# A change to a kernel

A Trainium2 kernel in Tile. Each change is traced through the code before it is run; then its result is given, and at the end why.

## The reference

~~~python
import jax, jax.numpy as jnp
from jax import lax
import numpy as np
D_MODEL = 1024
BATCH = 1
SEQ = 1024
DEPTH = 1
N_HEADS = 8
HEAD_DIM = 64
ATTN_WIDTH = N_HEADS * HEAD_DIM
IDX_HEADS = 8
IDX_DIM = 64
TOPK_MAX = 256
Q_BLOCK = 64
POOL_WIDTH = D_MODEL - ATTN_WIDTH
POOL_WINDOWS = (2, 4, 8, 16)
N_POOL_GROUPS = len(POOL_WINDOWS)
POOL_GROUP_DIM = POOL_WIDTH // N_POOL_GROUPS
D_FF = -(-8 * D_MODEL // (3 * 256)) * 256
ROPE_THETA = 10000.0
LN_EPS = 1e-5
ALPHA = (2.0 * DEPTH) ** 0.25
BETA = (8.0 * DEPTH) ** -0.25
N_MOD = 6
IN_SPLITS = (ATTN_WIDTH, ATTN_WIDTH, ATTN_WIDTH, POOL_WIDTH,
             IDX_HEADS * IDX_DIM, IDX_DIM, IDX_HEADS)
W_IN_COLS = sum(IN_SPLITS)
kernel_name = "hymba_dsa_pool_deepnorm_adaln"
def layer_norm(x, g, b):
    xf = x.astype(jnp.float32)
    mu = jnp.mean(xf, axis=-1, keepdims=True)
    var = jnp.mean(jnp.square(xf - mu), axis=-1, keepdims=True)
    y = (xf - mu) * lax.rsqrt(var + LN_EPS)
    return (y * g.astype(jnp.float32) + b.astype(jnp.float32)).astype(x.dtype)
def rope(x, pos):
    d = x.shape[-1]
    inv_freq = ROPE_THETA ** (-jnp.arange(0, d, 2, dtype=jnp.float32) / d)
    ang = pos[:, None] * inv_freq[None, :]
    cos = jnp.cos(ang)[None, :, None, :]
    sin = jnp.sin(ang)[None, :, None, :]
    xf = x.astype(jnp.float32)
    x1, x2 = jnp.split(xf, 2, axis=-1)
    out = jnp.concatenate([x1 * cos - x2 * sin, x2 * cos + x1 * sin], axis=-1)
    return out.astype(x.dtype)
def dsa_sparse_attention(q, k, v, iq, ik, iw):
    B, S = q.shape[0], q.shape[1]
    k_sel = min(TOPK_MAX, S // 4)
    nblk = S // Q_BLOCK
    pos_k = jnp.arange(S)
    ik_f = ik.astype(jnp.float32)
    def to_blocks(a):
        return a.reshape((B, nblk, Q_BLOCK) + a.shape[2:]).swapaxes(0, 1)
    def one_block(args):
        qb, iqb, iwb, t0 = args
        pos_q = t0 + jnp.arange(Q_BLOCK)
        causal = pos_k[None, :] <= pos_q[:, None]
        logits = jnp.einsum('bqhd,bsd->bqhs', iqb.astype(jnp.float32), ik_f) * (IDX_DIM ** -0.5)
        w = iwb.astype(jnp.float32) * (IDX_HEADS ** -0.5)
        score = jnp.einsum('bqh,bqhs->bqs', w, jax.nn.relu(logits))
        score = jnp.where(causal[None], score, -jnp.inf)
        _, idx = lax.top_k(score, k_sel)
        kg = jax.vmap(lambda kb, ib: kb[ib])(k, idx)
        vg = jax.vmap(lambda vb, ib: vb[ib])(v, idx)
        valid = idx <= pos_q[None, :, None]
        s = jnp.einsum('bqhd,bqkhd->bhqk', qb.astype(jnp.float32),
                       kg.astype(jnp.float32)) * (HEAD_DIM ** -0.5)
        s = jnp.where(valid[:, None], s, -jnp.inf)
        p = jax.nn.softmax(s, axis=-1)
        o = jnp.einsum('bhqk,bqkhd->bqhd', p, vg.astype(jnp.float32))
        return o.astype(q.dtype)
    starts = jnp.arange(nblk, dtype=jnp.int32) * Q_BLOCK
    out = lax.map(one_block, (to_blocks(q), to_blocks(iq), to_blocks(iw), starts))
    return out.swapaxes(0, 1).reshape(B, S, N_HEADS * HEAD_DIM)
def causal_multiscale_pool(u):
    B, S = u.shape[0], u.shape[1]
    ug = u.reshape(B, S, N_POOL_GROUPS, POOL_GROUP_DIM).astype(jnp.float32)
    cs = jnp.concatenate([jnp.zeros((B, 1, N_POOL_GROUPS, POOL_GROUP_DIM), jnp.float32),
                          jnp.cumsum(ug, axis=1)], axis=1)
    t = jnp.arange(S)
    outs = []
    for g, win in enumerate(POOL_WINDOWS):
        start = jnp.maximum(t + 1 - win, 0)
        sums = cs[:, t + 1, g] - cs[:, start, g]
        cnt = (t + 1 - start).astype(jnp.float32)
        outs.append(sums / cnt[None, :, None])
    pooled = jnp.stack(outs, axis=2)
    return (pooled - ug).astype(u.dtype)
def hybrid_mixer(h, w_in, w_pool, pool_scale, w_o):
    B, S = h.shape[0], h.shape[1]
    proj = h @ w_in
    offs = list(np.cumsum(IN_SPLITS)[:-1])
    q, k, v, u, iq, ik, iw = jnp.split(proj, offs, axis=-1)
    pos = jnp.arange(S, dtype=jnp.float32)
    q = rope(q.reshape(B, S, N_HEADS, HEAD_DIM), pos)
    k = rope(k.reshape(B, S, N_HEADS, HEAD_DIM), pos)
    v = v.reshape(B, S, N_HEADS, HEAD_DIM)
    iq = rope(iq.reshape(B, S, IDX_HEADS, IDX_DIM), pos)
    ik = rope(ik[:, :, None, :], pos)[:, :, 0, :]
    attn = dsa_sparse_attention(q, k, v, iq, ik, iw)
    pooled = causal_multiscale_pool(u)
    pool_out = jnp.einsum('bsgc,gcd->bsgd', pooled, w_pool).reshape(B, S, POOL_WIDTH) * pool_scale
    return jnp.concatenate([attn, pool_out], axis=-1) @ w_o
def swiglu(h, w_gate, w_up, w_down):
    return (jax.nn.silu(h @ w_gate) * (h @ w_up)) @ w_down
def setup_inputs(seed: int = 0) -> dict:
    key = jax.random.key(seed)
    ks = jax.random.split(key, 16)
    f32 = jnp.float32
    x = jax.random.normal(ks[0], (BATCH, SEQ, D_MODEL), f32)
    c = jax.random.normal(ks[1], (BATCH, D_MODEL), f32)
    w_mod = jax.random.normal(ks[2], (DEPTH, D_MODEL, N_MOD * D_MODEL), f32) * (0.5 * D_MODEL ** -0.5)
    b_mod = 0.02 * jax.random.normal(ks[3], (DEPTH, N_MOD * D_MODEL), f32)
    col_scale = np.concatenate([
        np.full(ATTN_WIDTH, 1.0), np.full(ATTN_WIDTH, 1.0),
        np.full(ATTN_WIDTH, BETA), np.full(POOL_WIDTH, BETA),
        np.full(IDX_HEADS * IDX_DIM, 1.0), np.full(IDX_DIM, 1.0), np.full(IDX_HEADS, 1.0)
    ]).astype(np.float32) * (D_MODEL ** -0.5)
    w_in = jax.random.normal(ks[4], (DEPTH, D_MODEL, W_IN_COLS), f32) * jnp.asarray(col_scale)
    w_pool = jax.random.normal(ks[5], (DEPTH, N_POOL_GROUPS, POOL_GROUP_DIM, POOL_GROUP_DIM), f32) * (POOL_GROUP_DIM ** -0.5)
    pool_scale = 1.0 + 0.1 * jax.random.normal(ks[6], (DEPTH, POOL_WIDTH), f32)
    w_o = jax.random.normal(ks[7], (DEPTH, D_MODEL, D_MODEL), f32) * (BETA * D_MODEL ** -0.5)
    ln1_g = 1.0 + 0.02 * jax.random.normal(ks[8], (DEPTH, D_MODEL), f32)
    ln1_b = 0.02 * jax.random.normal(ks[9], (DEPTH, D_MODEL), f32)
    w_gate = jax.random.normal(ks[10], (DEPTH, D_MODEL, D_FF), f32) * (D_MODEL ** -0.5)
    w_up = jax.random.normal(ks[11], (DEPTH, D_MODEL, D_FF), f32) * (BETA * D_MODEL ** -0.5)
    w_down = jax.random.normal(ks[12], (DEPTH, D_FF, D_MODEL), f32) * (BETA * D_FF ** -0.5)
    ln2_g = 1.0 + 0.02 * jax.random.normal(ks[13], (DEPTH, D_MODEL), f32)
    ln2_b = 0.02 * jax.random.normal(ks[14], (DEPTH, D_MODEL), f32)
    return {"x": x, "c": c, "w_mod": w_mod, "b_mod": b_mod, "w_in": w_in,
            "w_pool": w_pool, "pool_scale": pool_scale, "w_o": w_o,
            "ln1_g": ln1_g, "ln1_b": ln1_b, "w_gate": w_gate, "w_up": w_up,
            "w_down": w_down, "ln2_g": ln2_g, "ln2_b": ln2_b}
def reference(x, c, w_mod, b_mod, w_in, w_pool, pool_scale, w_o,
              ln1_g, ln1_b, w_gate, w_up, w_down, ln2_g, ln2_b):
    for l in range(DEPTH):
        mod = jax.nn.silu(c) @ w_mod[l] + b_mod[l]
        shift1, scale1, gate1, shift2, scale2, gate2 = [m[:, None, :] for m in jnp.split(mod, N_MOD, axis=-1)]
        h = x * (1.0 + scale1) + shift1
        mix = hybrid_mixer(h, w_in[l], w_pool[l], pool_scale[l], w_o[l])
        x = layer_norm(ALPHA * x + gate1 * mix, ln1_g[l], ln1_b[l])
        h = x * (1.0 + scale2) + shift2
        ffn = swiglu(h, w_gate[l], w_up[l], w_down[l])
        x = layer_norm(ALPHA * x + gate2 * ffn, ln2_g[l], ln2_b[l])
    return x
_drawn_inputs = setup_inputs
def setup_inputs(seed=0):
    import zlib
    import numpy as np
    out = dict(_drawn_inputs(seed))
    spreads = {}
    factors = {'b_mod': 8.0,
     'pool_scale': 8.0,
     'ln1_g': 8.841,
     'ln1_b': 8.357,
     'ln2_g': 7.54,
     'ln2_b': 7.87}
    for name, (base, spread) in spreads.items():
        noise = np.random.default_rng([zlib.crc32(name.encode()), seed]).standard_normal(out[name].shape)
        drawn = base * np.exp(spread * noise) if base else spread * noise
        out[name] = __import__('jax').numpy.asarray(drawn.astype(out[name].dtype))
    for name, factor in factors.items():
        out[name] = (out[name] * factor).astype(out[name].dtype)
    return out
~~~

## The kernel

This version passes the check below. Parts that the changes do not touch are left out, as marked.

~~~python
import math
from contextlib import ExitStack
import numpy as np
import concourse.bass as bass
import concourse.tile as tile
from concourse import mybir
from concourse.masks import make_identity
from concourse._compat import with_exitstack
F32 = mybir.dt.float32
F32R = mybir.dt.float32r
I32 = mybir.dt.int32
I16 = mybir.dt.int16
U16 = mybir.dt.uint16
BF16 = mybir.dt.bfloat16
AF = mybir.ActivationFunctionType
ALU = mybir.AluOpType
P = 128
S = 1024
D = 1024
NT = S // P
KT = D // P
NH = 8
HD = 64
TOPK = 256
FF = 2816
NFP = FF // P // 2
ALPHA = 2.0 ** 0.25
LN_EPS = 1e-5
WINDOWS = (2, 4, 8, 16)
BIG = 1.0e30
NEG = -3.0e38
NOT_TAKEN = -(2.0 ** 100)
TILES_A = [[4, 3], [2]]
TILES_V = [7, 6, 5]
PIN = "VAG"
W_POOL = (1, 3)
AHEAD = 2
AHEAD_SMALL = 2
NORM = 2
NORM_SMALL = 2
STEP_ORDER = "SPNT"
COPY_N = 4
COPY_V = (0,)
START_A = 5
MODS = (8, 2)
Q_AT = ((1, 0), (2, 0))
WARM = 66
SLACK = {"V": 0.3, "A": 0.4}
SYNC = 0.06
UPDATE = "G"
POOL_AT = 3
LEAD = 4
REGION_G = ((1, 2, 4, 5, 6), (1, 2, 4, 5, 6), (1, 2, 4, 6), (1, 2, 4, 6))
ACT_G = ("A11", "A22", "S2", "S3")
SUM_G = ("S2", "S3", "S4")
DOWN_AT = "gdgdgdggdgdgdd"
AFF_G = (7, 5, 3, 1)
LAST_V = 2
MID = ((3, 0), (3, 0.5), (3, 1), (2, 0), (2, 0.5), (2, 1), (1, 0), (0, 0))
def f_(ap):
    return ap.bitcast(F32)
class Times:
    GRAIN = 64
    def __init__(self):
        self.sbuf = [np.zeros(4096), np.full(4096, " "), np.zeros(4096), np.full(4096, " ")]
        self.psum, self.prev = {}, {}
        self.dma = 0.0
        self.fill = None
    def place(self, ap):
        if ap.name in self.prev or ap.name in self.psum:
            p = self.psum.setdefault(ap.name, [np.zeros(2), np.full(2, " "), np.zeros(2), np.full(2, " ")])
            o = ap.offset % 1024
            return p, slice(o // 512, (o + ap.shape[-1] - 1) // 512 + 1) if len(ap.shape) == 2 else slice(0, 2)
        rng = getattr(ap.tensor, "manual_sbuf_range", None)
# ... lines 75 to 87 left out
    def ready(self, q, outs, ins):
        t = 0.0
        for aps, kinds in ((outs, (0, 2)), (ins, (0,))):
            for ap in aps:
                if (p := self.place(ap)) is not None:
                    for k in kinds:
                        t = max(t, (p[0][k][p[1]] + SYNC * (p[0][k + 1][p[1]] != q)).max())
                    old = self.prev.get(ap.name)
                    if k == 2 and old in self.psum:
                        t = max(t, self.psum[old][2].max() + SYNC)
        return t
    def done(self, q, outs, ins, t):
        for aps, k in ((ins, 2), (outs, 0)):
            for ap in aps:
                if (p := self.place(ap)) is not None:
                    p[0][k][p[1]] = np.maximum(p[0][k][p[1]], t) if k else t
                    p[0][k + 1][p[1]] = q
class Queue:
    def __init__(self, tc, eng, name, pinned, times):
        self.tc, self.eng, self.name, self.pinned, self.times, self.t = tc, eng, name, pinned, times, 0.0
    def cost(self, op, out, k):
        n = 1
        for s_ in out.shape[1:]:
            n *= s_
        if self.name == "T":
            return 0.107 if op == "transpose" else max(n, 60) / 2400
        if self.name == "A":
            return max(0.19, 0.05 + n * 0.00088) + (0.09 if "accum_out" in k else 0)
        if self.name == "G":
            return 0.12 + n * {"tensor_tensor": 0.00225, "scalar_tensor_tensor": 0.0014}.get(op, 0.00125)
        if out.dtype in (BF16, I16, U16) and op in ("tensor_scalar", "tensor_tensor", "tensor_copy"):
            return 0.07 + n * (0.00065 if "accum_out" in k or op == "tensor_tensor" else 0.0003)
        return 0.07 + n * (0.00053 if op == "tensor_scalar" else 0.00106)
    def __getattr__(self, op):
        f = getattr(self.eng, op)
        def call(*a, **k):
# ... lines 124 to 135 left out
            if aps:
                at = max(self.t, tm.ready(self.name, outs, ins))
                self.t = at + self.cost(op, aps[0], k)
                tm.done(self.name, outs, ins, self.t)
            if self.name in self.pinned:
                self.tc.keep_in_program_order(ins_)
            return ins_
# ... lines 143 to 150 left out
):
    nc = tc.nc
    pinned, times = set(), Times()
    V, A, G, T, SP = (Queue(tc, e, n, pinned, times) for e, n in
                      ((nc.vector, "V"), (nc.scalar, "A"), (nc.gpsimd, "G"), (nc.tensor, "T"), (nc.sync, "S")))
    area, at = {}, (nc.sbuf_base + 31) // 32 * 32
    for nm_, words in (("H", 16384), ("K", 8192), ("V", 8192), ("W", 8192), ("X", 8640), ("C", 1280),
                       ("R", 3072), ("G", 1024), ("T", 2048)):
        area[nm_] = at
        at += 4 * words
    nc.alloc_sbuf_tensor("arena", [P, (at - nc.sbuf_base) // 4], F32)
    ps2 = ctx.enter_context(tc.tile_pool(name="ps2", bufs=2, space=bass.MemoryType.PSUM))
    ps1 = ctx.enter_context(tc.tile_pool(name="ps1", bufs=4, space=bass.MemoryType.PSUM))
    def buf(where, off, n, name, dt=F32):
        return nc.alloc_sbuf_tensor_at(f"{name}_{where}{off}", [P, n], dt, offset=area[where] + 4 * off).ap()
    n_ps = [0]
    ps_ring = {"ps1": [], "ps2": []}
    def ps_tile(pool, tag, n, depth, nm):
        n_ps[0] += 1
        t = pool.tile([P, n], F32, tag=tag, name=f"{nm}_{n_ps[0]}")
        ring = ps_ring[tag]
        times.prev[t[:, 0:n].name] = ring[-depth] if len(ring) >= depth else None
        ring.append(t[:, 0:n].name)
        return t
    def psA(nm="pa"):
        return ps_tile(ps1, "ps1", 512, 4, nm)
    def psB(nm="pb"):
        return ps_tile(ps2, "ps2", 1024, 2, nm)
    hT = [buf("H", k * 2048, 2048, "hT", F32R) for k in range(KT)]
    WS = [buf("W", k * 2048, 2048, "ws", F32R) for k in range(4)]
    RAW = [buf("R", i * 1024, 1024, "raw") for i in range(3)]
    GR = buf("G", 0, 1024, "gr")
    XS = buf("X", 0, 4224, "score")
    C = buf("C", 0, 768, "const")
    co = [0]
    def const(n):
        a = C[:, co[0] : co[0] + n]
        co[0] += n
        assert co[0] <= 768
        return a
# ... lines 191 to 210 left out
    def raw_slot():
        n_raw[0] += 1
        return RAW[(n_raw[0] - 1) % 3]
    def split(dst, raw, n, lo_eng=None):
        A.activation(dst[:, 0:n], raw, AF.Copy)
        (lo_eng or V).tensor_tensor(dst[:, n : 2 * n], raw, f_(dst[:, 0:n]), ALU.subtract)
    def load_w(dst, src, lo_eng=None):
        raw = raw_slot()
        SP.dma_start(raw, src)
        split(dst, raw, 1024, lo_eng)
    def hh(k, lo, t0, n):
        b = 1024 if lo else 0
        return hT[k][:, b + t0 : b + t0 + n]
    def ww(k, lo, c0, n):
        b = (1024 if lo else 0) + (k % 2) * 512
        return WS[k // 2][:, b + c0 : b + c0 + n]
    SPLITS = ((0, 0), (0, 1), (1, 0))
    def mm_k(ps, lhs, rhs, ks):
        for k in ks:
            for m, (a, b) in enumerate(SPLITS):
                T.matmul(ps, lhs(k, a), rhs(k, b), start=(k == 0 and m == 0), stop=(k == KT - 1 and m == 2))
# ... lines 232 to 250 left out
    def wikk(k, lo):
        b = (576 if lo else 0) + k * 72
        return wik[:, b : b + 72]
    def dot(wm, col):
        V.tensor_tensor_reduce(wm, wm, srow, 1.0, 0.0, ALU.mult, ALU.add, col)
# ... lines 256 to 291 left out
    V.tensor_tensor(silc, silc, ccol, ALU.mult)
    def rope(eng, dst, tmp, src, cosv, sinv):
        sv = src.rearrange("p n (two d) -> p n two d", two=2)
        tv = tmp.rearrange("p n (two d) -> p n two d", two=2)
        s4 = sinv.rearrange("p n (two d) -> p n two d", two=2)
        eng.tensor_tensor(tv, sv[:, :, ::-1, :], s4, ALU.mult)
        eng.tensor_tensor(dst, src, cosv, ALU.mult)
        eng.tensor_tensor(dst, dst, tmp, ALU.add)
    def bc(ap, n):
        return ap.unsqueeze(1).to_broadcast([P, n, 64])
    v3 = lambda ap: ap.rearrange("p (n d) -> p n d", d=64)
    def rope_tok(eng, raw, tmp, t):
        rope(eng, v3(raw), v3(tmp), v3(raw), bc(csv[:, t, 0, :], 8), bc(csv[:, t, 1, :], 8))
# ... lines 305 to 312 left out
    def rope_pool(t, pp):
        raw = rbr[:, (n_rb[0] % 3) * 512 : (n_rb[0] % 3) * 512 + 512]
        n_rb[0] += 1
        A.activation(raw, pp, AF.Copy)
        rope_tok(G, raw, ptmp, t)
        return raw
    def proj_pieces(t, w0=0):
        pp = psA("pj")
        def piece(k0):
            return lambda: mm_k(pp, lambda k, a: hh(k, a, t * P, P), lambda k, b: ww(k, b, 0, 512), [k0, k0 + 1])
        return pp, [piece(k0) for k0 in range(0, KT, 2)]
    q_spill = []
    raws = {}
    def q_evac(t, pp):
        q_spill.append((t, rope_pool(t, pp)))
    def q_flush(keep):
        while len(q_spill) > keep:
            t, raw = q_spill.pop(0)
            SP.dma_start(q_d[t], raw)
    def iq_take(i):
        A.activation(iqraw[:, (i - 2) * 512 : (i - 1) * 512], psq[i], AF.Copy)
    def iq_raw(i):
        return iqraw[:, (i - 2) * 512 : (i - 1) * 512]
# ... lines 336 to 338 left out
    MRING = [buf("T", 0, 1024, "modraw"), buf("T", 1024, 1024, "modraw"), buf("X", 6528, 1024, "modraw"),
             buf("V", 7168, 1024, "modraw")]
    n_m = [0]
    def mring():
        n_m[0] += 1
        return MRING[n_m[0] % 4]
    def gate_acc(row, acc, ring, ahead):
        slots = []
        def load(k):
            if k < KT:
                wm = ring()
                SP.dma_start(wm, wmg_in[row, k])
                slots.append(wm)
# ... lines 352 to 361 left out
    def kept(op, *a):
        own = "V" not in pinned
        pinned.add("V")
        getattr(V, op)(*a)
        if own:
            pinned.discard("V")
# ... lines 368 to 372 left out
        def load(u):
            if u < 16:
                SP.dma_start(ring[u % 3], wmc_in[u // 8, u % 8])
# ... lines 376 to 449 left out
    rrr = buf("K", 4096, 4096, "relu")
    def q_transpose(src):
        pt = psA("qT")
        for pr in range(4):
            T.transpose(pt[:, pr * P : (pr + 1) * P], src[:, pr * P : (pr + 1) * P], ident)
        return pt
    def q_operands(pt, qa, ql):
        pv = pt.rearrange("p (r t) -> p r t", t=P)
        qv = qa.rearrange("p (r e t) -> p r e t", e=2, t=P)
        A.activation(qv[0:64, :, 0, :], pv[0:64], AF.Copy)
        A.activation(qv[64:128, :, 1, :], pv[64:128], AF.Copy)
        A.activation(qv[64:128, :, 0, :], pv[0:64], AF.Copy)
        A.activation(qv[0:64, :, 1, :], pv[64:128], AF.Copy)
        lv = ql.rearrange("p (r t) -> p r t", t=P)
        V.tensor_tensor(lv[0:64], pv[0:64], f_(qv[0:64, :, 0, :]), ALU.subtract)
        V.tensor_tensor(lv[64:128], pv[64:128], f_(qv[64:128, :, 1, :]), ALU.subtract)
    def chunks(n):
        return [(c, min(512, n - c)) for c in range(0, n, 512)]
    def scores_pair(ps_e, ps_o, qa, ql, pr, kE, kO, n):
        for ps_, e, ks in ((ps_e, 0, kE), (ps_o, 1, kO)):
            for c0, w in chunks(n):
                T.matmul(ps_[:, c0 : c0 + w], qa[:, (2 * pr + e) * P : (2 * pr + e + 1) * P], ks[:, c0 : c0 + w],
                         start=True, stop=False)
        for c0, w in chunks(n):
            for ps_, e, ks in ((ps_e, 0, kE), (ps_o, 1, kO)):
                rows = slice(64 * e, 64 * e + 64)
                T.matmul(ps_[:, c0 : c0 + w], ql[rows, pr * P : (pr + 1) * P], ks[rows, c0 : c0 + w],
                         start=False, stop=True)
# ... lines 478 to 487 left out
    def iq_ops(i):
        return qa2[:, (i % 2) * 1024 : (i % 2) * 1024 + 1024], ql2[:, (i % 2) * 512 : (i % 2) * 512 + 512]
# ... lines 490 to 498 left out
    def score(i):
        return XS[:, s_off[i] : s_off[i] + P * (i + 1)]
# ... lines 501 to 504 left out
    def junkd(i):
        return junks.get(i, junk7)[:, 0 : P * (i + 1)]
# ... lines 507 to 515 left out
    def bisect(tiles, cols, on_act):
# ... lines 517 to 522 left out
        def trash(i):
            return (ja if on_act else junkd(i))[:, 0 : P * (i + 1)]
# ... lines 525 to 542 left out
        sum_w = sum(w_(i) for i in tiles)
        def search_v(bits, base, low):
            V.memset(cand, float(1 << (bits - 1)))
            for b in range(bits - 1, -1, -1):
                yield "V", 0.35 + 0.72 * sum_w
                for m, i in enumerate(tiles):
                    dt = U16 if low else I16
                    V.tensor_scalar(trash(i).bitcast(dt), kv[i].bitcast(dt), one(cand, m), one(base, m),
                                    ALU.is_ge, ALU.add, accum_out=one(cntc, m))
                V.tensor_scalar(pr, cntc, 0.0, float(1 << b), ALU.is_ge, ALU.mult)
                off = -float(1 << (b - 1)) if b > 0 else -1.0
                V.scalar_tensor_tensor(cand, pr, off, cand, ALU.add, ALU.add)
        def search_a(bits, low):
            V.memset(cand, 0.5 - float(1 << (bits - 1)))
            for b in range(bits - 1, -1, -1):
# ... lines 558 to 610 left out
    def open_stream(*a):
        pinned.update(PIN)
        b = bisect(*a)
        streams.append([T.t, next(b), b])
        times.fill = fill
    def start(st):
        return max(st[0], queues[st[1][0]].t)
    def advance(st):
        fill, times.fill = times.fill, None
        q = queues[st[1][0]]
        try:
            st[1] = next(st[2])
        except StopIteration:
            streams.remove(st)
        st[0] = q.t
        times.fill = fill
    def need(i):
        while i not in biased:
            advance(min(streams, key=start))
    def fill(q, until):
        while True:
            todo = [st for st in streams if (st[1][0] == q.name and start(st) + st[1][1] <= until + SLACK.get(q.name, 0.0))
                    or (st[1][0] == "G" and start(st) < until)]
            if not todo:
                return
            advance(min(todo, key=start))
    n_rr = [0]
    qt = [1, None, []]
    def q_piece():
        if not qt[2]:
            if qt[0] >= NT:
                return
            qt[1], qt[2] = proj_pieces(qt[0])
        qt[2].pop(0)()
        if not qt[2]:
            qpend.append((qt[0], qt[1]))
            qt[0] += 1
# ... lines 648 to 677 left out
        G.affine_select(dg, dg, pattern=[[-1, P]], compare_op=ALU.is_ge, fill=NEG, base=0, channel_multiplier=1)
# ... lines 679 to 682 left out
    PADW = 1040
    ub = [buf("V", i * PADW, PADW, "ub") for i in range(3)] + [buf("V", 7152, PADW, "ub")]
    phi, plo = buf("V", 3120, 1024, "phi", F32R), buf("V", 4144, 1024, "plo", F32R)
    KR = buf("K", 0, 8192, "kr", F32R)
    VF = [buf("V", q * 2048, 2048, "vf") for q in range(2)]
    kst = KR.rearrange("p (h s) -> p h s", s=S)
    vst = [v.rearrange("p (t h d) -> p t h d", h=NH, d=HD) for v in VF]
    def u_mm(g, c):
        pp = psA("u")
        mm_k(pp, lambda k, b: ww(k, b, g * P, P), lambda k, a: hh(k, a, c * 512, 512), range(KT))
        return pp
# ... lines 694 to 707 left out
    def u_split(g):
        cur, own = u_cur[g]
        V.scalar_tensor_tensor(cur[:, 16:PADW], cur[:, 16:PADW], 1.0 / WINDOWS[g], own[:, 16:PADW], ALU.mult, ALU.subtract)
        A.activation(phi, cur[:, 16:PADW], AF.Copy)
    def u_split2(g):
        cur, own = u_cur[g]
        V.tensor_tensor(plo, cur[:, 16:PADW], f_(phi), ALU.subtract)
    pouts = [buf("K", q * 1024, 1024, "pout") for q in range(2)]
    def u_pool(g):
        pout = pouts[g % 2]
        po = [psA("po"), psA("po")]
        for c in range(2):
            c0 = slice(c * 512, (c + 1) * 512)
            for n_, (wl, xs) in enumerate(((0, phi), (512, phi), (0, plo))):
                T.matmul(po[c], wps[:, wl + g * P : wl + (g + 1) * P], xs[:, c0], start=n_ == 0, stop=n_ == 2)
        for c in range(2):
            A.activation(pout[:, c * 512 : (c + 1) * 512], po[c], AF.Copy, scale=pscale[:, g : g + 1])
        SP.dma_start(pool_d[g], pout)
    def k_transpose(t, raw):
        pt = psA("kT")
        for pr in range(4):
            T.transpose(pt[:, pr * P : (pr + 1) * P], raw[:, pr * P : (pr + 1) * P], ident)
        pv = pt.rearrange("p (r t) -> p r t", t=P)
        kv = kst[:, :, t * P : (t + 1) * P].rearrange("p (r e) t -> p r e t", e=2)
        A.activation(kv[0:64, :, 0, :], pv[0:64], AF.Copy)
        A.activation(kv[64:128, :, 1, :], pv[64:128], AF.Copy)
        V.tensor_tensor(kv[64:128, :, 0, :], pv[0:64], f_(kv[0:64, :, 0, :]), ALU.subtract)
        V.tensor_tensor(kv[0:64, :, 1, :], pv[64:128], f_(kv[64:128, :, 1, :]), ALU.subtract)
    def v_take(t, pp):
        A.activation(vst[t // 4][:, t % 4], v3(pp), AF.Copy)
    def gate_fin(dst, acc, row, base):
        SP.dma_start(base, bg_in[row : row + 1, :].to_broadcast([P, 1024]))
        for c in range(2):
            pm = psA("gt")
            cc = slice(c * 512, (c + 1) * 512)
            T.matmul(pm, ones, acc[:, cc], start=True, stop=True)
            V.tensor_tensor(dst[:, cc], base[:, cc], pm, ALU.add)
    def w_loads(w_in):
        for kp in range(3):
            raws[kp] = raw_slot()
            SP.dma_start(raws[kp], w_in[kp])
        raws[3] = w_in
    def w_split(kp):
        split(WS[kp], raws[kp], 1024, G if kp in W_POOL else V)
        if kp == 0:
            raws[3], w_in = raw_slot(), raws[3]
            SP.dma_start(raws[3], w_in[3])
    late = {}
    def at_(slot, f):
        late.setdefault(slot, []).append(f)
# ... lines 758 to 771 left out
    def u_f(g, c):
        return lambda pp, ks: mm_k(pp, lambda k, b: ww(k, b, g * P, P), lambda k, a: hh(k, a, c * 512, 512), ks)
    def t_f(t):
        return lambda pp, ks: mm_k(pp, lambda k, a: hh(k, a, t * P, P), lambda k, b: ww(k, b, 0, 512), ks)
    def take(t, pp, slot):
        raw = rope_pool(t, pp)
        at_(slot, lambda: k_transpose(t, raw))
    groups = [("u", g, c) for g in (3, 2, 1, 0) for c in range(2)] + [("k", t, 0) for t in range(NT)] + [("v", t, 0) for t in range(NT)]
    PAIRS = (0, 6, 8, 14, 16)
    held, pair = {}, None
    for n_, (kind, a, b) in enumerate(groups):
# ... lines 783 to 819 left out
    def stat_cols(n):
        o = n_st[0]
        n_st[0] = (o + n) % 128 if o + n + n <= 128 else 0
        return stat[0][:, o : o + n]
# ... lines 824 to 830 left out
    def q_load(i):
        raw = raw_slot()[:, 0:512]
        SP.dma_start(raw, q_d[i])
        return raw
    def q_make(i, raw, pt=None):
        b = qab[i]
        qops[i] = (b[:, 0:1024], b[:, 1024:1536])
        q_operands(pt if pt is not None else q_transpose(raw), *qops[i])
    for s_ in (last, last + 1):
# ... lines 840 to 847 left out
    def cat_slot(g):
        return WS[g]
# ... lines 850 to 852 left out
    def u_scores(u):
        g, pr, i = u
        n = P * (i + 1)
        qa, ql = qops[i]
        if n <= 512:
            both = psB("s")
            pse, pso = both[:, 0:512], both[:, 512:1024]
        else:
            pse, pso = psB("s"), psB("s")
        scores_pair(pse, pso, qa, ql, pr, kst[:, 2 * pr, :], kst[:, 2 * pr + 1, :], n)
        live[u] = [pse, pso]
# ... lines 864 to 880 left out
    def u_norm(u):
        o_, sums = live[u]
        V.reciprocal(sums, sums)
        for sm, su in o_:
            G.tensor_scalar(sm, sm, su, 0.0, ALU.mult, ALU.add)
# ... lines 886 to 902 left out
    def pair_pv(g, pr):
        po = psA("o")
        J = 2 * g + 1
        for m, j in enumerate([0] + [J] + list(range(1, J))):
            q0 = P if j == J else 0
            for e in (0, 1):
                T.matmul(po[64 * e : 64 * e + 64, q0:256], vst[j // 4][:, j % 4, 2 * pr + e], ptb[pr % 2][e][:, j, q0:256],
                         start=(m == 0), stop=(m == J))
        return po
    def pair_cat(g, pr, po):
        ca = cat_slot(g)
        A.activation(ca[:, pr * 256 : (pr + 1) * 256], po[:, 0:256], AF.Copy)
        V.tensor_tensor(ca[:, 1024 + pr * 256 : 1024 + (pr + 1) * 256], po[:, 0:256], f_(ca[:, pr * 256 : (pr + 1) * 256]), ALU.subtract)
    HR = buf("H", 0, 28672, "hr", F32R)
    WO = [buf("V", 4096 + q * 2048, 2048, "wo", F32R) for q in (0, 1)] + [HR[:, 16384 + q * 2048 : 16384 + (q + 1) * 2048] for q in range(6)]
    wo_raw = {}
    def wo_load(k):
        wo_raw[k] = raw_slot()
        SP.dma_start(wo_raw[k], wo_in[k])
        G.tensor_tensor(wo_raw[k], wo_raw[k], GR, ALU.mult)
    def wo_split(k):
        split(WO[k], wo_raw[k], 1024)
    PLT = HR[:, 10240:16384].rearrange("p (g a q t) -> p g a q t", a=2, q=4, t=256)
    PLT0 = buf("T", 0, 2048, "plT", F32R).rearrange("p (a q t) -> p a q t", a=2, q=4)
    pl_raw = {}
    def pool_load(q):
        pl_raw[q] = raw_slot()
        SP.dma_start(pl_raw[q], pool_d[q])
    def pool_split(q):
        r = pl_raw[q].rearrange("p (g t) -> p g t", t=256)
        for hi, lo, src in ((PLT0[:, 0, q], PLT0[:, 1, q], r[:, 0]),
                            (PLT[:, ::-1, 0, q], PLT[:, ::-1, 1, q], r[:, 1:4])):
            A.activation(hi, src, AF.Copy)
            V.tensor_tensor(lo, src, f_(hi), ALU.subtract)
# ... lines 937 to 942 left out
    for n_, u in enumerate(units):
        g, pr, i = u
        for step in STEP_ORDER:
            if step == "S":
                while nxt < nu and nxt <= n_ + (AHEAD if units[nxt][0] > 1 else AHEAD_SMALL):
                    u_scores(units[nxt])
                    u_exp(units[nxt])
                    nxt += 1
            elif step == "P" and i % 2 == 1 and n_ > 0:
                pair_cat(*units[n_ - 1][0:2], pair_pv(*units[n_ - 1][0:2]))
            elif step == "N":
                while nrm < nu and nrm <= n_ + (NORM if units[nrm][0] > 1 else NORM_SMALL):
                    u_norm(units[nrm])
                    nrm += 1
# ... lines 957 to 960 left out
        if n_ >= MODS[0]:
            for _ in range(MODS[1]):
                next(mod_steps, None)
        if g > 0 and (pr, i % 2) in Q_AT:
            t = 2 * (g - 1) + 1 - Q_AT.index((pr, i % 2))
            q_make(t, q_load(t))
        if g == 0 and n_ == nu - 7:
            wo_load(0)
        if g == 0 and n_ == nu - 5:
            wo_split(0)
            wo_load(1)
            wo_load(2)
    while streams:
        advance(streams[0])
    times.fill = None
# ... lines 976 to 987 left out
    XR = [buf("X", t * 1024, 1024, "res") for t in range(NT)]
    ORDER = [7, 6, 5, 4, 3, 2, 1, 0]
    for t in ORDER:
        SP.dma_start(XR[t], x_in[t * P : (t + 1) * P, :])
    def cat_op(k, lo, t):
        g, q0 = t // 2, (t % 2) * P
        if k < 4:
            b = lo * 1024 + k * 256 + q0
            return cat_slot(g)[:, b : b + P]
        return (PLT[:, 3 - g] if g else PLT0)[:, lo, k - 4, q0 : q0 + P]
# ... lines 998 to 1024 left out
    def wo_mm(pp, t, k, c):
        for m, (a, b) in enumerate(SPLITS):
            T.matmul(pp, cat_op(k, a, t), WO[k][:, b * 1024 + c * 512 : b * 1024 + (c + 1) * 512],
                     start=(k == 0 and m == 0), stop=(k == KT - 1 and m == 2))
    def wo_evac(t, c, pp):
        z = XR[t][:, c * 512 : (c + 1) * 512]
        V.scalar_tensor_tensor(z, z, float(np.float32(ALPHA)), pp, ALU.mult, ALU.add)
    B11, T3, T2, B21, T1, T4, B22 = range(7)
    TOK = HR.rearrange("p (i b w) -> p i b w", b=7, w=1024)
    STAGE = [buf("W", g * 2048, 2048, "stage") for g in range(4)]
    def staged(i, b):
        s_, q = (0 if b in (B11, B21, B22, 7) else 1), {B11: 0, B21: 1, B22: 2, 7: 3, T1: 0, T2: 1, T3: 2, T4: 3}[b]
        return STAGE[(1 if i == 3 else 3) - s_][:, q * 512 : (q + 1) * 512]
    def region_t(t):
        z, i = XR[t], (7 - t) // 2
        for c in range(2):
# ... lines 1041 to 1044 left out
            for k in range(4):
                kk = 4 * c + k
                s_, b_ = h2c[:, kk : kk + 1], h2c[:, 8 + kk : 9 + kk]
                dst = q[:, k * P : (k + 1) * P]
                if c == 0 and t < 2:
                    V.tensor_scalar(dst, pt[:, k * P : (k + 1) * P], s_, b_, ALU.mult, ALU.add)
                else:
                    A.activation(dst, pt[:, k * P : (k + 1) * P], AF.Identity, bias=b_, scale=s_)
    def region_sums(i):
        f = lambda b: staged(i, b)
        q12 = f(7)
        V.tensor_tensor(f(T1), q12, f(B11), ALU.subtract)
        G.tensor_tensor(f(T3), f(B22), q12, ALU.subtract)
        V.tensor_tensor(f(T2), f(B22), f(T1), ALU.subtract)
        V.tensor_tensor(f(T4), f(B21), f(T2), ALU.subtract)
    def region_split(i):
        f = lambda b: staged(i, b)
        for b in (B11, T3, T2, B21, T1, T4, B22):
            A.activation(TOK[:, i, b, 0:512], f(b), AF.Copy)
            (G if b in REGION_G[i] else V).tensor_tensor(TOK[:, i, b, 512:1024], f(b), f_(TOK[:, i, b, 0:512]), ALU.subtract)
    RING = [buf("V", 6144, 1024, "wblk", F32R), buf("V", 7168, 1024, "wblk", F32R)]
    RING += [buf("T", q * 1024, 1024, "wblk", F32R) for q in range(2)]
    NRING = len(RING)
    FIRST = [buf("R", 2048, 1024, "wblk", F32R)] + RING + [buf("W", 6144 + q * 1024, 1024, "wblk", F32R) for q in range(2)]
    SETS = [buf("R", 0, 2048, "wraw"), buf("W", 0, 2048, "wraw")]
    ACTS = {"A11": buf("W", 4096, 1024, "act", F32R), "S4": buf("W", 5120, 1024, "act", F32R),
            "A12": buf("W", 2048, 1024, "act", F32R), "A22": buf("W", 3072, 1024, "act", F32R),
            "S1": buf("R", 2048, 1024, "act", F32R),
            "S2": buf("W", 6144, 1024, "act", F32R), "S3": buf("W", 7168, 1024, "act", F32R)}
    PLAIN = [ACTS[a_] for a_ in ("A11", "S1", "A12", "A22")]
    GTMP = [buf("V", 4096 + q * 512, 512, "gtmp") for q in range(4)]
    UTMP = [buf("X", 8192 + q * 512, 512, "utmp") for q in range(3)]
    STEPS = (("A11", B11), ("S3", T3), ("S2", T2), ("A12", B21), ("S1", T1), ("S4", B22), ("A22", T4))
    DOWN = (("A11", "B11", True, (22,)), ("A12", "B21", False, (11,)), ("S1", "T1", True, (22,)), ("A22", "T4", False, (-21,)),
            ("S3", "T3", True, (22,)), ("S4", "B22", False, (-12,)), ("S2", "T2", True, (22,)))
    loads, blocks = [], []
    for p in range(NFP):
        sets = {}
        for kind in ("g", "d", "u"):
            if kind == "d" and not 1 <= p < NFP - 1:
                continue
            n_set = sets[kind] = len(loads)
            loads.append((kind, p - 1 if kind == "d" else p))
        names = {"g": [s_[0] for s_ in STEPS], "d": [d_[1] for d_ in DOWN], "u": [s_[0] for s_ in STEPS]}
        for kind in (DOWN_AT if "d" in sets else "g" * 7) + "u" * 7:
            w_ = names[kind].pop(0)
            blocks.append((sets[kind], w_, not names[kind]))
    for p in (NFP - 2, NFP - 1):
        blocks += [(len(loads), (fi, c), fi * c == 1) for c in (0, 1) for fi in (0, 1)]
        loads.append(("d", p))
    pos = {"made": 0, "used": 0}
    def block(n):
        if n < 7:
            return FIRST[n]
        if n < len(blocks) - 8 or n >= len(blocks) - 4:
            return RING[(n - 7) % NRING]
        return TOK[:, 1, n + 8 - len(blocks)]
    def raw_set(n):
        return SETS[(n + 1) % 2 if n else 0]
    def load_set(n):
        if n < len(loads):
            kind, p = loads[n]
            SP.dma_start(raw_set(n), {"g": wg_in, "u": wup_in, "d": wd_in}[kind][p])
    def make_block():
        if pos["made"] == len(blocks):
            return
        n_set, w_, end = blocks[pos["made"]]
        dst = block(pos["made"])
        pos["made"] += 1
        r = raw_set(n_set)
        a11, a12, a21, a22 = (r[:, q * 512 : (q + 1) * 512] for q in range(4))
        if loads[n_set][0] == "d":
            gated = lambda x, c: G.tensor_tensor(x, x, GR[:, c * 512 : (c + 1) * 512], ALU.mult)
            if type(w_) is tuple:
                fi, c = w_
                src = r[:, fi * 1024 + c * 512 : fi * 1024 + (c + 1) * 512]
                gated(src, c)
            else:
                src = {"B11": a11, "B21": a21, "T1": a11, "T4": a21, "T3": a12, "B22": a22, "T2": a11}[w_]
                if w_ in ("B11", "B21"):
                    gated(src, 0)
                elif w_ == "T1":
                    gated(a12, 1)
                    G.tensor_tensor(a11, a12, a11, ALU.subtract)
                elif w_ == "T4":
                    gated(a22, 1)
                    G.tensor_tensor(a11, a22, a11, ALU.subtract)
                    G.tensor_tensor(a21, a11, a21, ALU.subtract)
                elif w_ == "T3":
                    G.tensor_tensor(a12, a22, a12, ALU.subtract)
        else:
            src = {"A11": a11, "S3": a11, "S2": a11, "A12": a12, "S1": a21, "A22": a22, "S4": a12}[w_]
            if w_ == "S3":
                G.tensor_tensor(a11, a11, a21, ALU.subtract)
            elif w_ == "S2":
                G.tensor_tensor(a11, a22, a11, ALU.subtract)
            elif w_ == "S1":
                G.tensor_tensor(a21, a21, a22, ALU.add)
            elif w_ == "S4":
                G.tensor_tensor(a12, a12, a11, ALU.subtract)
        split(dst, src, 512, G if loads[n_set][0] == "d" and type(w_) is str else V)
        if end and n_set:
            load_set(n_set + 2)
    def use_blocks(n):
        pos["used"] += n
        lead = LEAD + 4 if pos["used"] >= len(blocks) - 11 else LEAD
        while pos["made"] < min(pos["used"] + lead, len(blocks)):
            make_block()
    def act_split(dst, s, j, eng):
        A.activation(dst[:, j], s[:, j], AF.Copy)
        eng.tensor_tensor(dst[:, 512 + j.start : 512 + j.stop], s[:, j], f_(dst[:, j]), ALU.subtract)
    gu_bank, gu_blk = {}, {}
    def gu_step(kind, n, i0, ni, act):
        gu_blk[n] = pos["used"] + (n if i0 + ni < 4 else n == 4)
        j = slice(i0 * P, (i0 + ni) * P)
        if n in (0, 1, 3):
            gu_bank["ADxB"[n]] = psA("gu")[:, 0 : ni * P]
        ps_ = gu_bank["ADABAAD"[n]]
        def mm(out_, m_, ks, new):
            w_, b = block(gu_blk[m_]), STEPS[m_][1]
            pv = out_.rearrange("p (i q) -> p i q", q=P)
            for k in ks:
                for m, (x, y) in enumerate(SPLITS):
                    T.matmul(pv, w_[:, x * 512 + k * P : x * 512 + (k + 1) * P], TOK[:, i0 : i0 + ni, b, y * 512 + k * P : y * 512 + (k + 1) * P],
                             start=(new and k == 0 and m == 0), stop=(k == 3 and m == 2), skip_group_check=True)
        t1, t2, t4 = (x[:, j] for x in ((GTMP[0], GTMP[1], GTMP[3]) if kind == "g" else UTMP))
        def out(q, val):
            s_ = GTMP[(0, 2, 1, 3)[q]]
            if kind == "g":
                A.activation(s_[:, j], val, AF.Silu)
                return
            V.tensor_tensor(s_[:, j], s_[:, j], val, ALU.mult)
            if type(act) is list:
                act_split(act[q], s_, j, V if q == 2 else G)
                return
            g11, g12, g21, g22 = GTMP
            if q != 1:
                nm_ = {0: "A11", 2: "A12", 3: "A22"}[q]
                act_split(act[nm_], s_, j, G if nm_ in ACT_G else V)
            for nm_, dst, x, y, op in {1: (("S1", UTMP[0], g21, g22, ALU.add), ("S3", UTMP[2], g11, g21, ALU.subtract),
                                           ("S2", g11, UTMP[0], g11, ALU.subtract)),
                                       2: (("S4", g12, g11, g12, ALU.subtract),)}.get(q, ()):
                (G if nm_ in SUM_G else V).tensor_tensor(dst, x, y, op)
                act_split(act[nm_], dst, j, G if nm_ in ACT_G else V)
        mm(ps_, n, range(2 if n == 3 else 4), n in (0, 1, 3))
        if n in (0, 2, 4):
            A.activation((t1, None, t2, None, t4)[n], ps_, AF.Copy)
        if n == 4:
            mm(gu_bank["B"], 3, (2, 3), False)
            V.tensor_tensor(t4, t4, gu_bank["D"], ALU.add)
            out(3, t4)
            V.tensor_tensor(t1, t1, gu_bank["B"], ALU.add)
            out(0, t1)
        elif n == 5:
            out(1, ps_)
        elif n == 6:
            V.tensor_tensor(t2, t2, ps_, ALU.add)
            out(2, t2)
        if i0 + ni == 4:
            use_blocks((1, 1, 1, 0, 2, 1, 1)[n])
    def gate_up(kind, act, after=None):
        for n in range(7):
            gu_step(kind, n, 0, 4, act)
            if after is not None:
                after(n)
    def act_op(q, lo, t):
        o = lo * 512 + (7 - t) // 2 * P
        return q[t % 2][:, o : o + P]
    first = {}
    pw = psB("wo")
    first[(7, 0)], first[(7, 1)] = pw[:, 0:512], pw[:, 512:1024]
    pw = psB("wo")
    first[(6, 0)], first[(6, 1)] = pw[:, 0:512], pw[:, 512:1024]
    first[(5, 0)], first[(5, 1)] = psA("wo"), psA("wo")
    for k in range(KT):
        for t in (7, 6, 5):
            for c in range(2):
                wo_mm(first[(t, c)], t, k, c)
# ... lines 1223 to 1227 left out
    SP.dma_start(GR, ln_in[0:1, 0:1024].to_broadcast([P, 1024]))
    mid = [lambda: region_t(7), lambda: region_t(6), lambda: (region_sums(0), region_split(0)), lambda: region_t(5), lambda: region_t(4),
           lambda: (region_sums(1), region_split(1)), lambda: region_t(3), lambda: (region_t(2), region_sums(2))]
    mid = dict(zip(MID, mid))
    for t in (4, 3, 2, 1, 0):
        if t == 4:
            ps_ = psA("wo"), psA("wo")
        else:
            pw = psB("wo")
            ps_ = pw[:, 0:512], pw[:, 512:1024]
        for c in range(2):
            for k in range(KT):
                wo_mm(ps_[c], t, k, c)
            for at in ((t, c), (t, c + 0.5)):
                if at in mid:
                    mid[at]()
        for c in range(2):
            wo_evac(t, c, ps_[c])
        layer_norm_tile(XR[t])
        if t == 2:
# ... lines 1248 to 1258 left out
    for n in range(7):
        gu_step("g", n, 0, 2, None)
        if n == 1:
            region_t(1)
# ... lines 1263 to 1267 left out
    def E(rc, i):
        t = 7 - 2 * i if rc >= 20 else 6 - 2 * i
        return XR[t][:, 0:512] if rc % 10 == 1 else XR[t][:, 512:1024]
    todo = list(ORDER)
    def affine(n=0):
        if todo:
            t = todo.pop(0)
            V.tensor_tensor(XR[t], XR[t], GR, ALU.mult)
            (G if t in AFF_G else V).tensor_tensor(XR[t], XR[t], lnb, ALU.add)
            if t % 2 == 0:
                for to in (12, 21):
                    G.tensor_tensor(E(to, (7 - t) // 2), E(to, (7 - t) // 2), E(22, (7 - t) // 2), ALU.subtract)
            if not todo:
                SP.dma_start(GR, g2_d.to_broadcast([P, 1024]))
    for n in range(7):
        gu_step("g", n, 2, 2, None)
        if n in (1, 3, 5, 6):
            affine()
    gate_up("u", ACTS, lambda n: affine())
    bank = {}
    def down_step(p, n):
        a_, w_, new, (to,) = DOWN[n]
        wd_ = block(pos["used"])
        if new:
            pb = [psB("dn"), psB("dn")]
            bank.update({i: pb[i // 2][:, (i % 2) * 512 : (i % 2 + 1) * 512] for i in range(4)})
        for i in range(4):
            for m, (a, b) in enumerate(SPLITS):
                T.matmul(bank[i], ACTS[a_][:, a * 512 + i * P : a * 512 + (i + 1) * P], wd_[:, b * 512 : (b + 1) * 512],
                         start=(new and m == 0), stop=(m == 2), skip_group_check=True)
            z = E(abs(to), i)
            op = ALU.add if to > 0 else ALU.subtract
            if p == 0 and (n == 0 or not new):
                V.scalar_tensor_tensor(z, z, float(np.float32(ALPHA)), bank[i], ALU.mult, op)
            else:
                V.tensor_tensor(z, z, bank[i], op)
        use_blocks(1)
    for p in range(1, NFP - 1):
        n_g = n_d = 0
        for kind in DOWN_AT:
            if kind == "g":
                gu_step("g", n_g, 0, 4, None)
                n_g += 1
            else:
                down_step(p - 1, n_d)
                n_d += 1
        gate_up("u", ACTS if p < NFP - 2 else PLAIN)
    for i in range(4):
        for to in (12, 21):
            G.tensor_tensor(E(to, i), E(to, i), E(22, i), ALU.add)
    gate_up("g", None)
    acts = PLAIN + [TOK[:, 0, q] for q in range(4)]
    gate_up("u", acts[4:8])
    while pos["made"] < len(blocks):
        make_block()
    lnb2 = raw_set(len(loads) - 2)
    SP.dma_start(lnb2, ln_in[1:2, :].to_broadcast([P, 2048]))
    for t in ORDER:
        parts = (0, 512, 1024) if t != ORDER[-1] else (0, 512, 768, 1024)
        for c0, c1 in zip(parts, parts[1:]):
            c, n = c0 // 512, c1 - c0
            pp = psA("dn")[:, 0:n]
            for q in range(4):
                wd_ = block(pos["used"] + 4 * (q // 2) + 2 * c + q % 2)
                for m, (a, b) in enumerate(SPLITS):
                    T.matmul(pp, act_op(acts[2 * q : 2 * q + 2], a, t), wd_[:, b * 512 + c0 % 512 : b * 512 + c0 % 512 + n],
                             start=(q == 0 and m == 0), stop=(q == 3 and m == 2))
            z = XR[t][:, c0:c1]
            V.tensor_tensor(z, z, pp, ALU.add)
        z, g_, b_ = XR[t], lnb2[:, 0:1024], lnb2[:, 1024:2048]
        cols = [(0, 1024)]
        if t in ORDER[0:-LAST_V]:
# ... lines 1340 to 1348 left out
def host_layout(inputs):
# ... lines 1350 to 1355 left out
    win = a["w_in"][0]
    pos = np.arange(S, dtype=np.float32)
    ex = (-np.arange(0, HD, 2, dtype=np.float32) / np.float32(HD)).astype(np.float64)
    inv = (10000.0 ** ex).astype(np.float32)
    ang = (pos[:, None] * inv[None, :]).astype(np.float64)
    cos, sin = np.cos(ang).astype(np.float32), np.sin(ang).astype(np.float32)
    cs = np.concatenate([cos, cos, -sin, sin], axis=1)
    cnt = np.ones((4, 16), np.float32)
    for g, w in enumerate(WINDOWS):
        for t in range(16):
            cnt[g, t] = np.float32(w) / np.float32(min(t + 1, w))
    gu = lambda w: f(w.reshape(8, P, NFP, 2, P).transpose(2, 1, 3, 0, 4).reshape(NFP, P, 2048))
    pair = lambda w: f(w.reshape(4, 2, P, 512).transpose(0, 2, 1, 3).reshape(4, P, 1024))
    return {
        "x": f(x),
# ... lines 1371 to 1392 left out
        "wup": gu(a["w_up"][0]),
        "wd": f(a["w_down"][0].reshape(NFP, 2, P, 1024).transpose(0, 2, 1, 3).reshape(NFP, P, 2048)),
    }
_INS = ["x", "xT", "c", "cs", "cnt", "crow", "wma", "wmc", "wmg", "bcol", "bg", "wiq", "wikw", "wu", "wq", "wk", "wv",
        "wpool", "pscale", "wo", "lncol", "ln", "wg", "wup", "wd"]
def kernel(**inputs):
# ... lines 1399 to 1401 left out
    from concourse.bass_utils import run_bass_kernel_spmd as _run
    nc = _bacc.Bacc("TRN2", target_bir_lowering=False, num_devices=1, dynamic_dma_scratch_size=1024)
    host = host_layout(inputs)
    arrays, args = {}, []
    for name in _INS:
        a = host[name]
        arrays[f"in_{name}_dram"] = a
        args.append(nc.dram_tensor(f"in_{name}_dram", a.shape, _mybir.dt.from_np(a.dtype), kind="ExternalInput").ap())
    args.append(nc.dram_tensor("out_0_dram", (S, D), _mybir.dt.float32, kind="ExternalOutput").ap())
# ... lines 1411 to 1415 left out
~~~

## The check

Each version is built for the chip and then run in the instruction-level simulator with its race detector on. The run must end, and the outputs must be finite and agree with the reference within bounds. A version can fail by a data race, a semaphore race, a deadlock, NaN or inf, wrong values, a read of memory that it has not written, or a refusal by the build. The simulator fills memory that was never written with NaN and refuses most reads of bytes that still belong to an earlier tile. Tile gives a tile its slot at its first write; tiles of one tag take their slots in the order in which the code first writes them, while other ready work may be reordered; a deadlock over slots is found when the kernel is built. The race detector takes semaphore waits and drains, with what follows from them, as order. Queue order serves between TensorE's matmuls and transposes, except in the row-tile case below; on another engine it does not order a compute instruction's write after an earlier compute instruction's read, whatever the distance. It also counts as data races, when nothing orders them, two engines on one PSUM bank and 32-partition quadrant, reads included; two matmuls from different row tiles of one tiling mode into one bank and quadrant; and two Pool instructions in which different Q7 cores both read or both write the same 16 partitions, the cores being counted from each operand's start partition. A wait on an engine's compute instruction covers its earlier compute instructions. Most reads of SBUF or PSUM bytes last written under another tensor's name are refused, padding included.

## Change 1, to the kernel above

~~~diff
--- before.py
+++ after.py
@@ -51,9 +51,9 @@
 POOL_AT = 3
 LEAD = 4
 REGION_G = ((1, 2, 4, 5, 6), (1, 2, 4, 5, 6), (1, 2, 4, 6), (1, 2, 4, 6))
-ACT_G = ("A11", "A22", "S2", "S3")
+ACT_G = ("S2", "S3", "S4")
 SUM_G = ("S2", "S3", "S4")
-DOWN_AT = "gdgdgdggdgdgdd"
+DOWN_AT = "ggdgdgdgdgdgduduuuuuu"
 AFF_G = (7, 5, 3, 1)
 LAST_V = 2
 MID = ((3, 0), (3, 0.5), (3, 1), (2, 0), (2, 0.5), (2, 1), (1, 0), (0, 0))
@@ -1086,7 +1086,7 @@
             n_set = sets[kind] = len(loads)
             loads.append((kind, p - 1 if kind == "d" else p))
         names = {"g": [s_[0] for s_ in STEPS], "d": [d_[1] for d_ in DOWN], "u": [s_[0] for s_ in STEPS]}
-        for kind in (DOWN_AT if "d" in sets else "g" * 7) + "u" * 7:
+        for kind in DOWN_AT if "d" in sets else "g" * 7 + "u" * 7:
             w_ = names[kind].pop(0)
             blocks.append((sets[kind], w_, not names[kind]))
     for p in (NFP - 2, NFP - 1):
@@ -1154,8 +1154,8 @@
         A.activation(dst[:, j], s[:, j], AF.Copy)
         eng.tensor_tensor(dst[:, 512 + j.start : 512 + j.stop], s[:, j], f_(dst[:, j]), ALU.subtract)
     gu_bank, gu_blk = {}, {}
-    def gu_step(kind, n, i0, ni, act):
-        gu_blk[n] = pos["used"] + (n if i0 + ni < 4 else n == 4)
+    def gu_step(kind, n, i0, ni, act, halves=True):
+        gu_blk[n] = pos["used"] + (n if i0 + ni < 4 else n == 4 and halves)
         j = slice(i0 * P, (i0 + ni) * P)
         if n in (0, 1, 3):
             gu_bank["ADxB"[n]] = psA("gu")[:, 0 : ni * P]
@@ -1175,22 +1175,27 @@
                 return
             V.tensor_tensor(s_[:, j], s_[:, j], val, ALU.mult)
             if type(act) is list:
-                act_split(act[q], s_, j, V if q == 2 else G)
+                act_split(act[q], s_, j, V)
                 return
             g11, g12, g21, g22 = GTMP
+            todo_ = []
             if q != 1:
-                nm_ = {0: "A11", 2: "A12", 3: "A22"}[q]
-                act_split(act[nm_], s_, j, G if nm_ in ACT_G else V)
+                todo_.append(({0: "A11", 2: "A12", 3: "A22"}[q], s_))
             for nm_, dst, x, y, op in {1: (("S1", UTMP[0], g21, g22, ALU.add), ("S3", UTMP[2], g11, g21, ALU.subtract),
                                            ("S2", g11, UTMP[0], g11, ALU.subtract)),
                                        2: (("S4", g12, g11, g12, ALU.subtract),)}.get(q, ()):
                 (G if nm_ in SUM_G else V).tensor_tensor(dst, x, y, op)
-                act_split(act[nm_], dst, j, G if nm_ in ACT_G else V)
-        mm(ps_, n, range(2 if n == 3 else 4), n in (0, 1, 3))
+                todo_.append((nm_, dst))
+            for nm_, src in todo_:
+                A.activation(act[nm_][:, j], src[:, j], AF.Copy)
+                low.append(lambda nm_=nm_, src=src: (G if nm_ in ACT_G else V).tensor_tensor(
+                    act[nm_][:, 512 + j.start : 512 + j.stop], src[:, j], f_(act[nm_][:, j]), ALU.subtract))
+        mm(ps_, n, range(2 if n == 3 and halves else 4), n in (0, 1, 3))
         if n in (0, 2, 4):
             A.activation((t1, None, t2, None, t4)[n], ps_, AF.Copy)
         if n == 4:
-            mm(gu_bank["B"], 3, (2, 3), False)
+            if halves:
+                mm(gu_bank["B"], 3, (2, 3), False)
             V.tensor_tensor(t4, t4, gu_bank["D"], ALU.add)
             out(3, t4)
             V.tensor_tensor(t1, t1, gu_bank["B"], ALU.add)
@@ -1201,7 +1206,10 @@
             V.tensor_tensor(t2, t2, ps_, ALU.add)
             out(2, t2)
         if i0 + ni == 4:
-            use_blocks((1, 1, 1, 0, 2, 1, 1)[n])
+            use_blocks((1, 1, 1, 0, 2, 1, 1)[n] if halves else 1)
+        while low:
+            low.pop(0)()
+    low = []
     def gate_up(kind, act, after=None):
         for n in range(7):
             gu_step(kind, n, 0, 4, act)
@@ -1302,22 +1310,23 @@
             else:
                 V.tensor_tensor(z, z, bank[i], op)
         use_blocks(1)
+    pinned.update("TVAG")
     for p in range(1, NFP - 1):
-        n_g = n_d = 0
+        n_of = {"g": 0, "d": 0, "u": 0}
         for kind in DOWN_AT:
-            if kind == "g":
-                gu_step("g", n_g, 0, 4, None)
-                n_g += 1
+            n = n_of[kind]
+            n_of[kind] += 1
+            if kind == "d":
+                down_step(p - 1, n)
             else:
-                down_step(p - 1, n_d)
-                n_d += 1
-        gate_up("u", ACTS if p < NFP - 2 else PLAIN)
+                gu_step(kind, n, 0, 4, None if kind == "g" else ACTS if p < NFP - 2 else PLAIN, kind == "u")
     for i in range(4):
         for to in (12, 21):
             G.tensor_tensor(E(to, i), E(to, i), E(22, i), ALU.add)
     gate_up("g", None)
     acts = PLAIN + [TOK[:, 0, q] for q in range(4)]
     gate_up("u", acts[4:8])
+    pinned.clear()
     while pos["made"] < len(blocks):
         make_block()
     lnb2 = raw_set(len(loads) - 2)
~~~

### Trace

1. The hunks in order.
- `ACT_G` changes which low halves go to GpSimd. `DOWN_AT` becomes a 21-letter string of g, d and u.
- The `blocks` loop takes its whole order from `DOWN_AT` when a "d" set exists. This touches ring slots and the `load_set` timing on `SETS`.
- `gu_step` gains `halves`, which changes `gu_blk`, the k range of step 3 and the `use_blocks` counts.
- `out`: list-type `act` splits use V. Dict-type splits do the sums first, then the A copies, and defer the low halves to `low`.
- `low` is drained at the end of `gu_step`.
- The main loop interleaves g, d and u. `pinned` holds "TVAG" until after the last `gate_up`.

2. Count of `DOWN_AT`: positions 0 g0, 1 g1, 2 d0, 3 g2, 4 d1, 5 g3, 6 d2, 7 g4, 8 d3, 9 g5, 10 d4, 11 g6, 12 d5, 13 u0, 14 d6, 15 to 20 u1 to u6. Each kind has seven entries. The conditional parses as `DOWN_AT if ... else ("g"*7 + "u"*7)`, so p=0 and p=10 keep 14 blocks and the total length is unchanged.

3. Block indices. With `halves` False (g in the loop), `gu_blk[n] = pos["used"]` and one block is used per step, which matches the interleaved order. For u, `halves` is True: u3 uses 0 blocks, u4 takes `used + 1` and uses 2. u3 and u4 sit at positions 17 and 18, so they are adjacent and the indices agree. In the loop, g3 runs k 0 to 3 with start at k=0 and stop at k=3, a complete group.

4. Does the raw set ping-pong still hold? `raw_set(n) = SETS[(n + 1) % 2 if n else 0]`. Loads are g0=0, u0=1, then p=1: g=2, d=3, u=4, and p=2: 5, 6, 7. Sets 2 and 4 share `SETS[1]`; sets 3 and 5 share `SETS[0]`.
- Set 4 is loaded by `load_set(n_set + 2)` at the end block of set 2 (g6, position 11). Its first block is u0 at position 13, which is later.
- Set 5 is loaded at d6 (position 14), and first used at position 0 of the next trip.
- Set 6 (d, p=2) is loaded at u6 (position 20) and first used at position 2 of the next trip.
- Set 3 is loaded at the end of set 1, the last block before p=1.
- p=9 has sets 26 to 28, p=10 has 29 and 30, and the final d sets are 31 and 32. Each loads at the end of the set two before it, ahead of its first block.

Every load follows the last read of its buffer and precedes the first read of its own set.

5. In-place order inside a raw set: `names[kind].pop(0)` keeps the order per kind, so the chains on `a11`, `a12`, `a21` see the same sequence. Closed by that line.

6. Ring depth: `NRING` is 4 and `LEAD` is 4. Making block used+3 overwrites the slot of block used-1, whose matmuls are already traced. At u3 nothing is made, so block B survives for `mm(gu_bank["B"], 3, (2, 3), False)` in u4, which precedes `use_blocks(2)`. The longer lead starts at `len(blocks) - 11`, within p=10, where the order is unchanged.

7. Does u0 ahead of d6 clobber anything d6 needs? d6 reads `ACTS["S2"]`, its block, and writes ps2 banks. u0 writes a ps1 bank and `UTMP[0]`. The first `ACTS` write of the trip comes at u4, `out(3, t4)`, position 18, after d6. `UTMP[0]` last held S1 of the previous trip, whose low half was drained at that u5. No overlap remains.

8. The reordering inside `out` for dict `act`.
- q=3 and q=0 (u4): no sums. A copies `GTMP[3]` to A22 and `GTMP[0]` to A11; the low halves run at the end of u4. `GTMP[0]` is next changed at u5 (`S2` into `g11`), after the drain.
- q=1 (u5): S1 = g21+g22 into `UTMP[0]`, S3 = g11-g21 into `UTMP[2]`, S2 = `UTMP[0]`-g11 into g11. S3 reads g11 before S2 overwrites it. The copies read `UTMP[0]`, `UTMP[2]`, g11, each holding its own sum.
- q=2 (u6): `s_ = GTMP[(0, 2, 1, 3)[2]]` is `GTMP[1]`, which is `g12`. `todo_` receives `("A12", s_)` first, with no instruction yet.

9. Is A12 taken before `g12` is overwritten? In the old code `act_split(act[nm_], s_, ...)` copied both halves of A12 before the sum loop. In the new code the sum loop runs first: `("S4", g12, g11, g12, ALU.subtract)` issues `tensor_tensor(g12, g11, g12)`, so `GTMP[1]` now holds S2-A12. Only afterwards does `for nm_, src in todo_` issue `A.activation(act["A12"][:, j], src[:, j], AF.Copy)` with `src` equal to `GTMP[1]`. Dependencies follow trace order, so this read comes after the GpSimd write. The deferred low half reads the same overwritten buffer. `ACTS["A12"]` therefore equals `ACTS["S4"]`, on every schedule.

10. Does the wrong A12 reach the output? `DOWN[1]` is `("A12", "B21", False, (11,))`: it accumulates A12·B21 onto A11·B11 and adds the bank into `E(11, i)`. Dict `act` is used in the first `gate_up("u", ACTS, ...)` and for p=1 to 8, whose results feed `down_step` 0 to 8. So columns 0:512 of the even token tiles get (S2-A12)·B21 in place of A12·B21 for nine of eleven feature pairs. The values are finite and were written by ordinary instructions, and the error is of the size of the down projection contribution.

11. List `act` (p=9 with `PLAIN`, p=10 with `acts[4:8]`): `act_split(act[q], s_, j, V)` returns early, with SBUF operands on V. Legal and unaffected by step 9.

12. `low` as a name: it is bound at the enclosing level right after `def gu_step`, before the first call. The lambdas bind `nm_` and `src` by default and run within the same call, so `j` and `act` are current. GpSimd operands for S2, S3, S4 are all SBUF and span 128 partitions from partition 0.

13. Can pinning deadlock on PSUM slots? ps1 has four slots, and each gate or up pass takes three tiles (A at n=0, D at n=1, B at n=3). The u0 tile is the fourth beside g's A, D, B, so it takes the slot that they leave, whose tile was last read in the previous u pass. u1 and u3 reuse slots of g's tiles: g's B, g's A, last read at g6, or g's D, last read at g4. Down steps take two ps2 tiles at d0, d2, d4, d6, and the V reads of the earlier pair are traced before. Every release is traced before the write that waits on it, so program order on all four engines is a valid order. The lines of `call` that time and pin instructions are partly left out.

14. PSUM neighbours: A reads `ps_` at steps 0, 2, 4 between matmul groups on bank A, with V reading D and B, as separate tiles. Tile serialises two engines on one bank within a tile, which covers the pairs of `bank[i]` in a ps2 tile.

15. Weighing. Block order, set loads, ring slots and PSUM slots close by steps 3 to 7 and 13. No unordered access, unwritten read or illegal operand was found that would be met earlier. The overwrite of `g12` before the A12 copy is certain on every schedule. The forecast is a run that builds and finishes with finite values that differ from the reference beyond the bound.

Verdict before the run: it gives wrong values (chance of passing: 3 in 100).

### Result

The version gave wrong values.

~~~text
output 0 (1, 1024, 1024): relative error 4.591e-01 (under 2e-2 is asked for); farthest at (0, 883, 148): -29.21221160888672 for 40.3587760925293
~~~

## Trying a fix

Step 9 of the trace found this fault: the relative error 4.591e-01 and the value -29.21 for 40.36 at (0, 883, 148) fit A12 taken from `g12` after S4 overwrote it. Since the deferred low half also reads `g12`, S4 needs another buffer.

~~~diff
--- before.py
+++ after.py
@@ -1184,5 +1184,5 @@
             for nm_, dst, x, y, op in {1: (("S1", UTMP[0], g21, g22, ALU.add), ("S3", UTMP[2], g11, g21, ALU.subtract),
                                            ("S2", g11, UTMP[0], g11, ALU.subtract)),
-                                       2: (("S4", g12, g11, g12, ALU.subtract),)}.get(q, ()):
+                                       2: (("S4", UTMP[0], g11, g12, ALU.subtract),)}.get(q, ()):
                 (G if nm_ in SUM_G else V).tensor_tensor(dst, x, y, op)
                 todo_.append((nm_, dst))
~~~

`g12` now stays intact through both halves of A12. `UTMP[0]` is free at u6: S1 in it was copied and its low half drained at u5, `t2` is `UTMP[1]`, and the next u0 comes after S4's drain. No space or PSUM slot is added, and nothing later reads S4 from `g12`. The remaining risk is an ordering, slot or pinning fault that the completed failing run did not show, which is small. Chance of passing: 94 in 100.

The patched version passed the check.

The run confirms that moving S4's result off `g12` restores the values; the patched version was not run on a chip. It cures the fault and keeps the deferred low halves. The cost is that `UTMP[0]` stays in use until S4's low half. "S4 needs another buffer" is too strong: both halves of A12 could instead be issued before S4, giving up the deferral for that one operand.

## Why change 1 failed

The deciding rule comes from the code and Tile's tracking: a read traced after a write to the same buffer gets the written value. The original kernel has the same in-place S4 line, and it was safe because `act_split(act[nm_], s_, ...)` took both halves of A12 before the sum loop. A chip would compute the same wrong A12, since the order is in the program (not run).

The trace in hindsight. The forecast was right, and step 9 decided it.

Step 10 holds in "columns 0:512 of the even token tiles": `E(11, i)` has rc below 20, so the `6 - 2 * i` branch gives tiles 6, 4, 2, 0. Row 883 lies in tile 6 and column 148 in 0:512.

Step 13 is false in "g's A, last read at g6" and "g's D, last read at g4": `gu_bank["ADABAAD"[n]]` puts step 6 on D, so A is last read at g5 and D at g6. Both reads are still traced before u1 and u3, so the conclusion of the step stands.

Step 13 rested partly on left-out lines; the finished run of the failing version, and that of the patched version, settle the deadlock doubt, since a deadlock over slots is found when the kernel is built.

To carry over. When a change defers or batches the copies out of scratch buffers, resolve every alias of each source (here `s_` and `g12`) and check that no write to it, in place or not, is traced between the old position of the read and the new one.
